# A change to a kernel

A Trainium2 kernel in Tile. Each change is traced through the code before it is run; then its result is given, and at the end why.

## The inputs

From the reference program:

~~~python
D_MODEL = 1024
BATCH = 1
SEQ = 256
DEPTH = 2
GRID_W = 64
CTX_LEN = 256
HEAD_DIM = 128
FNET_GROUPS = 4
FNET_GROUP_DIM = 64
FNET_WIDTH = FNET_GROUPS * FNET_GROUP_DIM
GQA_Q_HEADS = 6
GQA_KV_HEADS = 2
GQA_GROUP = GQA_Q_HEADS // GQA_KV_HEADS
AB_IN_WIDTH = FNET_WIDTH + (GQA_Q_HEADS + 2 * GQA_KV_HEADS) * HEAD_DIM
AB_OUT_WIDTH = FNET_WIDTH + GQA_Q_HEADS * HEAD_DIM
ROPE_THETA = 10000.0
Q_BLOCK = 128
NA_HEADS = 8
NA_WIDTH = NA_HEADS * HEAD_DIM
NA_KH = 8
NA_KW = 16
NA_ROWS_PER_BLOCK = Q_BLOCK // GRID_W
NEG_INF = -1e30
N_EXPERTS = 64
TOP_K = 8
EXPERT_DIM = 256
SHARED_DIM = 256
ROUTE_SCALE = 2.5
MOE_BLOCK = 128
DN_ALPHA = (2 * DEPTH) ** 0.25
DN_BETA = (8 * DEPTH) ** -0.25
N_EVEN = (DEPTH + 1) // 2
N_ODD = DEPTH // 2
LN_EPS = 1e-6
RMS_EPS = 1e-6
kernel_name = "hybrid_fourier_gqa_natten_moe_deepnorm"
_drawn_inputs = setup_inputs
def setup_inputs(seed: int = 0) -> dict:
    key = jax.random.key(seed)
    ks = iter(jax.random.split(key, 32))
    D = D_MODEL
    def nrm(shape, scale):
        return jax.random.normal(next(ks), shape, jnp.float32) * scale
    return {
        "x": nrm((BATCH, SEQ, D), 1.0),
        "c": nrm((BATCH, D), 1.0),
        "ctx": nrm((BATCH, CTX_LEN, D), 1.0),
        "c_ctx": nrm((D,), 1.0),
        "w_mod": nrm((DEPTH, D, 6 * D), 0.5 * D ** -0.5),
        "b_mod": nrm((DEPTH, 6 * D), 0.02),
        "ln1_g": 1.0 + nrm((DEPTH, D), 0.05),
        "ln1_b": nrm((DEPTH, D), 0.02),
        "ln2_g": 1.0 + nrm((DEPTH, D), 0.05),
        "ln2_b": nrm((DEPTH, D), 0.02),
        "ab_w_in": nrm((N_EVEN, D, AB_IN_WIDTH), D ** -0.5),
        "ab_w_fnet": nrm((N_EVEN, FNET_GROUPS, FNET_GROUP_DIM, FNET_GROUP_DIM), FNET_GROUP_DIM ** -0.5),
        "ab_q_norm": 1.0 + nrm((N_EVEN, HEAD_DIM), 0.05),
        "ab_k_norm": 1.0 + nrm((N_EVEN, HEAD_DIM), 0.05),
        "ab_w_out": nrm((N_EVEN, AB_OUT_WIDTH, D), AB_OUT_WIDTH ** -0.5 * DN_BETA),
        "na_w_in": nrm((N_ODD, D, 3 * NA_WIDTH), D ** -0.5),
        "na_rpb": nrm((N_ODD, NA_HEADS, 2 * NA_KH - 1, 2 * NA_KW - 1), 0.5),
        "na_w_out": nrm((N_ODD, NA_WIDTH, D), NA_WIDTH ** -0.5 * DN_BETA),
        "moe_w_router": nrm((DEPTH, D, N_EXPERTS), D ** -0.5),
        "moe_bias": nrm((DEPTH, N_EXPERTS), 0.01),
        "moe_w_gate": nrm((DEPTH, N_EXPERTS, D, EXPERT_DIM), D ** -0.5),
        "moe_w_up": nrm((DEPTH, N_EXPERTS, D, EXPERT_DIM), D ** -0.5),
        "moe_w_down": nrm((DEPTH, N_EXPERTS, EXPERT_DIM, D), EXPERT_DIM ** -0.5 * DN_BETA),
        "sh_w_gate": nrm((DEPTH, D, SHARED_DIM), D ** -0.5),
        "sh_w_up": nrm((DEPTH, D, SHARED_DIM), D ** -0.5),
        "sh_w_down": nrm((DEPTH, SHARED_DIM, D), SHARED_DIM ** -0.5 * DN_BETA),
    }
def setup_inputs(seed=0):
    import zlib
    import numpy as np
    out = dict(_drawn_inputs(seed))
    spreads = {}
    factors = {'ctx': 3.64, 'ab_q_norm': 8.0, 'ab_k_norm': 8.0, 'na_rpb': 8.0}
    for name, (base, spread) in spreads.items():
        noise = np.random.default_rng([zlib.crc32(name.encode()), seed]).standard_normal(out[name].shape)
        drawn = base * np.exp(spread * noise) if base else spread * noise
        out[name] = __import__('jax').numpy.asarray(drawn.astype(out[name].dtype))
    for name, factor in factors.items():
        out[name] = (out[name] * factor).astype(out[name].dtype)
    return out
~~~

## The kernel

This version passes the check below. Parts that the changes do not touch are left out, as marked.

~~~python
import math
from contextlib import ExitStack, nullcontext
from itertools import chain
import numpy as np
import concourse.bass as bass
import concourse.tile as tile
from concourse import mybir
from concourse.bass import ds
from concourse._compat import with_exitstack
F32 = mybir.dt.float32
F32R = mybir.dt.float32r
BF = mybir.dt.bfloat16
I32 = mybir.dt.int32
AF = mybir.ActivationFunctionType
OP = mybir.AluOpType
# ... lines 16 to 18 left out
D = 1024
# ... lines 20 to 22 left out
NJ = 8
# ... lines 24 to 95 left out
def tile_block(ctx: ExitStack, tc: tile.TileContext, I, out):
    nc = tc.nc
    V, A, G, T, S = nc.vector, nc.scalar, nc.gpsimd, nc.tensor, nc.sync
    const = ctx.enter_context(tc.tile_pool(name="const", bufs=1))
    wp = ctx.enter_context(tc.tile_pool(name="wp", bufs=1))
    keep = ctx.enter_context(tc.tile_pool(name="keep", bufs=1))
    pp = ctx.enter_context(tc.tile_pool(name="pp", bufs=8, space=PSUM))
    dp = ctx.enter_context(tc.tile_pool(name="dp", bufs=1, space=DRAM))
    def bank(dt=F32):
        return pp.tile([128, 512], dt, name="bank", tag="bank")
# ... lines 106 to 113 left out
    def k4(shape, name="k4", dt=F32):
        return keep.tile(shape, dt, name=name, tag="k4", bufs=NK4)
    def k2(shape, name="k2", dt=F32):
        return keep.tile(shape, dt, name=name, tag="k2", bufs=5)
    def t8(shape, name="t8", dt=F32R):
        return keep.tile(shape, dt, name=name, tag="t8", bufs=4)
# ... lines 120 to 129 left out
    class Stream:
        def __init__(self, ahead):
            self.items, self.n_load, self.n_work, self.ahead = [], 0, 0, ahead
        def add(self, load, work):
# ... lines 134 to 160 left out
    acc = {}
# ... lines 162 to 168 left out
    G.iota(it, pattern=[[1, 512]], base=-int(FAR), channel_multiplier=0, allow_small_or_imprecise_dtypes=True)
    ib = const.tile([128, 160], BF, name="ib")
    G.iota(ib, pattern=[[1, 160]], base=1, channel_multiplier=0, allow_small_or_imprecise_dtypes=True)
    pid = const.tile([128, 1], F32, name="pid")
    G.iota(pid, pattern=[[1, 1]], base=0, channel_multiplier=1, allow_small_or_imprecise_dtypes=True)
    dif = k2([128, 128], "dif")
    G.iota(dif, pattern=[[1, 128]], base=0, channel_multiplier=-1, allow_small_or_imprecise_dtypes=True)
    ub = const.tile([128, 128], BF, name="ub")
    V.tensor_scalar(ub, dif, 0.0, None, op0=OP.is_gt)
# ... lines 178 to 205 left out
    for l in range(2):
        raw.append(const.tile([128, 7, 2, NJ], F32, name=f"raw{l}"))
        par.append(const.tile([128, 8 + 2 * l, NJ], F32, name=f"par{l}"))
# ... lines 209 to 212 left out
    def busy(n):
        p = bank()
        for _ in range(n):
            T.matmul(p[:, :128], onesf, onesf, start=True, stop=True)
# ... lines 217 to 232 left out
    def mod_columns(l, s, p, wait=False):
        def copy():
            m = k2([128, 512], "mods")
            A.copy(m, p)
            pend_mod.append(lambda: V.reduce_sum(raw[l][:, s // 2, :, (s % 2) * 4:(s % 2) * 4 + 4], group_rows(m), axis=AX.X))
# ... lines 238 to 279 left out
    def mod_stream(st, l, slices, done, alloc=w8, wait=False):
        stt = {}
        def item(s, h):
            def load():
                w = alloc([128, 4, 512])
                S.dma_start(w, mwt[l, :, 4 * h:4 * h + 4, s * 512:s * 512 + 512])
                return w
# ... lines 287 to 294 left out
        def last(w):
# ... lines 296 to 346 left out
    def rsqrt(y, v, t):
        V.tensor_scalar(t.bitcast(I32), v.bitcast(I32), 1, None, op0=OP.arith_shift_right)
        V.tensor_scalar(y.bitcast(I32), t.bitcast(I32), -1.0, float(0x5f3759df - 2 ** 31), op0=OP.mult, op1=OP.add)
        V.tensor_scalar(v, v, 0.5, None, op0=OP.mult)
        for _ in range(3):
            V.tensor_mul(t, y, y)
            V.tensor_mul(t, t, v)
            V.scalar_tensor_tensor(y, t, 1.5, y, op0=OP.subtract, op1=OP.mult)
    class Stats:
        def __init__(self, pool, n, bufs=1):
            self.mv = pool.tile([128, n, 2], F32, name="mv", tag=f"mv{n}", bufs=bufs)
            self.rs = pool.tile([128, 3, n], F32, name="rs", tag=f"rs{n}", bufs=bufs)
            self.pool, self.n = pool, n
        def of(self, xs, root=False):
            for t, x in enumerate(xs):
                st = self.pool.tile([128, 2, 6], F32, name="st", tag="st", bufs=2)
                for k in range(2):
                    V.bn_stats(st[:, k], x[:, k * 512:k * 512 + 512])
                V.bn_aggr(self.mv[:, t], st.rearrange("p a b -> p (a b)"))
            y, v, t = [self.rs[:, k] for k in range(3)]
            V.tensor_scalar(v, self.mv[:, :, 1], EPS, None, op0=OP.add)
            if root:
                A.activation(t, self.mv[:, :, 1], AF.Sqrt, bias=epst)
                V.reciprocal(y, t)
                V.tensor_mul(t, y, y)
                V.scalar_tensor_tensor(t, t, -0.5, v, op0=OP.mult, op1=OP.mult)
                self.last = V.scalar_tensor_tensor(y, t, 1.5, y, op0=OP.add, op1=OP.mult)
            else:
                rsqrt(y, v, t)
            return self
        def __getitem__(self, t):
            return self.mv[:, t, 0:1], self.rs[:, 0, t:t + 1]
    def softmax(p, nk, mixp, scale, bias=None):
# ... lines 380 to 384 left out
        V.tensor_scalar(mx[:, 1:2], mx[:, 0:1], -scale, None, op0=OP.mult)
        A.activation(ps[:, :nk], p[:, :nk], AF.Exp, bias=mx[:, 1:2], scale=scale, accum_out=mx[:, 2:3])
        V.reciprocal(mx[:, 3:4], mx[:, 2:3])
        V.tensor_scalar(ps[:, :nk], ps[:, :nk], mx[:, 3:4], None, op0=OP.mult)
        return ps
    def transpose_P(ps, nk, PT, q0):
# ... lines 391 to 394 left out
        order["PT"] = A.copy(PT[:, :n, q0:q0 + 128], p[:, :nk].rearrange("p (n q) -> p n q", q=128))
    order = {}
    def behind():
        return tc.issue_after(order["PT"].ins) if "PT" in order else nullcontext()
    def w_parts(shape, src, eng=V):
        wh, wl = k4(shape, "wh", F32R), k4(shape, "wl", F32R)
        order["parts"] = split(wh, wl, src, eng)
        return wh, wl
    ready_parts = {}
    def prefetch(w, jj, eng=V):
        if (id(w), jj) not in ready_parts:
            ready_parts[id(w), jj] = w_parts([128, 2, 512], two(w, jj), eng)
    def project(w, out_mm, tick, n=4, eng=V, nxt=None, within=None):
        ps = [bank() for _ in range(n)]
        for jj in range(0, NJ, 2):
            prefetch(w, jj, eng)
            wh, wl = ready_parts.pop((id(w), jj))
            if nxt:
                if jj + 2 < NJ:
                    prefetch(w, jj + 2, eng)
                elif nxt() is not None:
                    prefetch(nxt(), 0, eng)
# ... lines 417 to 424 left out
        def f(p, i, j, wh, wl):
            sl = slice(i * 128, i * 128 + 128)
            mm3(p, h(0, j, sl), h(1, j, sl), wh, wl, j == 0, j == NJ - 1)
        return f
    def channel_major(h, n):
        def f(p, i, j, wh, wl):
            c = slice(i * 128, i * 128 + 128)
            xh, xl = h(0, j, slice(0, n)), h(1, j, slice(0, n))
            mm3(p[:, :n], wh[:, c], wl[:, c], xh, xl, j == 0, j == NJ - 1)
# ... lines 434 to 438 left out
    def w_out_split(store, n, q, w):
        if q == 0:
            store[n] = [halves("wo", F32R) for _ in range(2)]
        hi, lo = [two(o, 2 * q) for o in store[n]]
        split(hi, lo, w, G)
    def mixer_ab(mp, st):
# ... lines 445 to 450 left out
        xt.extend(load_x(t) for t in range(4))
# ... lines 452 to 456 left out
        def mod_quarter(k):
            p = bank()
            for h_, w in enumerate(wm.pop(k)):
                if k == 0:
                    busy((10, 5)[h_])
                mod_mm(p, w.rearrange("p j s n -> p j (s n)"), range(4 * h_, 4 * h_ + 4))
            m = k2([128, 512], "mods")
            with tc.issue_after(order["parts"][0].ins) if k else nullcontext():
                A.copy(m, p)
            def later():
                q = group_rows(m)
                for a in range(2):
                    order["quarter"] = V.reduce_sum(raw[0][:, a, :, 2 * k:2 * k + 2], q[:, :, 2 * a:2 * a + 2], axis=AX.X)
                mod_affine(0, slice(2 * k, 2 * k + 2))
            pend_mod.append(later)
        mod_quarter(0)
        prefetch(ws[2], 0)
        busy(3)
# ... lines 475 to 479 left out
        busy(6)
        gn = mp.tile([128, 2, 128], F32, name="gn")
        for q, nm in enumerate(("ab_q_norm", "ab_k_norm")):
            ap = I[nm][0]
            G.dma_start(gn[:, q], bass.AP(tensor=ap.tensor, offset=ap.offset, ap=[[0, 128], [1, 128]]))
        cs = k2([128, 2, 2, 128], "cs")
        with tc.issue_after(order["quarter"].ins):
            V.memset(cs[:, 0, 0, 0:1], 0.0)
        G.dma_start(cs, I["rope"].rearrange("(t p) k d -> p t k d", p=128))
        cg = k4([128, 2, 2, 2, 128], "cg")
        gsw = gn.rearrange("p q (h a i) -> p q h a i", h=2, a=2)
        for t in range(2):
            G.tensor_mul(cg[:, t, 0], gn, cs[:, t, 0:1].to_broadcast([128, 2, 128]))
            for q in range(2):
                d = cg[:, t, 1, q].rearrange("p (h a i) -> p h a i", h=2, a=2)
                c_ = cs[:, t, 1].rearrange("p (h a i) -> p h a i", h=2, a=2)
                for a in range(2):
                    G.tensor_mul(d[:, :, a], gsw[:, q, :, 1 - a], c_[:, :, a])
# ... lines 498 to 500 left out
        qkT = [k4([128, 2, 512], "qkT") for _ in range(4)]
        vf = [k4([128, 4, 256], "vf") for _ in range(2)]
        def heads(x, s, q, h0):
            n = 2
            x = x.rearrange("p t (h d) -> p t h d", d=128)
            t1, t2 = [k2([128, 2, n, 128], "tt") for _ in range(2)]
            rr = mp.tile([128, 3, 4], F32, name="rr", tag="rr", bufs=6)
            r0, r1, r2 = [rr[:, k, :2 * n] for k in range(3)]
            for t in range(2):
                for k in range(n):
                    A.activation(t1[:, t, k], x[:, t, k], AF.Square, accum_out=rr[:, 1, t * n + k:t * n + k + 1])
            V.tensor_scalar(r1, r1, 1.0 / HD, EPS, op0=OP.mult, op1=OP.add)
# ... lines 513 to 526 left out
            def later():
# ... lines 528 to 531 left out
                A.copy(qkT[h0 // 2][:, :, s * 256:s * 256 + 256], p.rearrange("p (h q) -> p h q", h=2))
            return later
        def part(n, steps, within=None):
# ... lines 535 to 537 left out
            pj = [k4([128, 2, 512], "pj") for _ in range(2)] if nh == 4 else k4([128, 4, 256], "pj")
            xs = pj if nh == 4 else [pj[:, 0:2], pj[:, 2:4]]
            for t in range(4):
                A.copy(xs[t // 2][:, t % 2], ps[t][:, c0:c0 + nh * 128])
                if n == 0:
                    A.copy(vf[0][:, t], ps[t][:, :256])
                elif n == 2:
                    A.copy(vf[1][:, t], ps[t][:, 256:])
            return [lambda k=k, o=o: heads(xs[k][:, :, o * 128:o * 128 + 256], k, int(n == 2), (0, 2, 6)[n] + o)
                    for k in range(2) for o in range(0, nh, 2)]
        def fourier_0():
# ... lines 549 to 554 left out
            for hf in range(2):
                A.activation(bd[64 * hf:64 * hf + 64, :, :, 64 * hf:64 * hf + 64],
# ... lines 557 to 559 left out
        def fourier_a(gp):
            ab[gp] = k4([128, 2, 2, 256], "ab")
            for s in range(2):
# ... lines 563 to 565 left out
                A.copy(ab[gp][:, :, s, :], p.rearrange("p (k n) -> p k n", k=2))
# ... lines 567 to 578 left out
        def attend(h, s, t, ps):
            n = 4 if s == 0 else 2
            if t == 0:
                PTs[0] = k4([128, 4, 256], "PT")
# ... lines 583 to 595 left out
        def attention(extra):
            sms, late = {}, None
            for i in range(len(units) + 3):
# ... lines 599 to 603 left out
                if late:
                    late()
                late = None
                if 2 <= i < len(units) + 2:
                    late = attend(*units[i - 2], sms.pop(i - 2))
# ... lines 609 to 639 left out
        def pre(fs, k, out):
            return lambda: out.append(fs[k]())
# ... lines 642 to 646 left out
        xt.clear()
        l0 = loads(0)
        lq = part(1, steps(l0[0] + [pre(lk, 0, o1)], [pre(lk, 1, o1)] + l0[1], [run(o1, 0)] + l0[2], [run(o1, 1)] + l0[3]))
        yh, yl = [[t8([128, 4, 512], "yT") for _ in range(2)] for _ in range(2)]
        lq[0], lq[1] = (lambda f: lambda: o2.append(f()))(lq[0]), lq[1]
# ... lines 652 to 654 left out
        lq0 = part(0, steps([pre(lq, 1, o2)], [run(o2, 0), pre(lq, 2, o2)], [lambda: next(att), run(o2, 1), pre(lq, 3, o2)],
                            [lambda: next(att), run(o2, 2)]))
        o3.append(lq0[0]())
        o3.append(lq0[1]())
        fc = k4([128, 1024], "fc")
        dft = fc[:, 0:1024].rearrange("p (t n) -> p t n", t=2)
        cw = k4([128, 1024], "cw")
# ... lines 662 to 665 left out
        zero = k4([128, D], "zero")
        G.memset(zero, 0.0)
# ... lines 668 to 670 left out
        G.dma_start(cd, I["dftc"].rearrange("k a b -> a k b"))
        G.dma_start(wf, I["ab_w_fnet"][0].rearrange("g a b -> a g b"))
        G.memset(bd, 0.0)
        ex.update({2: [run(o2, 3)], 5: [fourier_0], 7: [o3[0], o3[1]], 8: [lambda: fourier_a(0)], 10: [lambda: fourier_b(0)],
                   12: [lambda: fourier_a(1)], 14: [lambda: fourier_b(1)]})
        at = [9 + 6 * n + 2 * q - (q > 1) for n in range(2) for q in range(4)]
# ... lines 677 to 679 left out
        def out_split(k):
            w_out_split(wo, k // 4, k % 4, wl_.pop(k))
            if k + 3 < 8:
                out_load(k + 3)
        for k in range(8):
            if k < 3:
                ex.setdefault(5 + k, []).append(lambda k=k: out_load(k))
            ex.setdefault(at[k], []).append(lambda k=k: out_split(k))
        for _ in att:
            pass
        return (lambda q, j, sl: (yh, yl)[q][j // 4][:, j % 4, sl]), wo
    na = {}
    def preload_na():
        W = I["na_w_in"][0].rearrange("(j p) n -> p j n", p=128)
        def load(c):
            w = halves()
            for h in range(2):
# ... lines 697 to 713 stand in the diff
        st = Stream(2)
        mod_stream(st, 1, range(6, 12), mod_rows,
                   lambda shape: mp.tile(shape, F32, name="mh", tag="mh", bufs=2))
        bt = []
        for t in range(2):
            b = w8([128, 8, 256], name="bias")
            S.dma_start(b, I["na_bias"][t])
            bt.append(b)
# ... lines 722 to 727 left out
        def fill(n, steps):
            steps = iter(steps)
            tick = lambda: next(steps)()
            qT[n] = k4([128, 4, 256], "qT")
            ps = project(na[n], channel_major(h, 256), tick, nxt=lambda: na[2 + n])
            del na[n]
            for i in range(4):
                A.activation(qT[n][:, i], ps[i][:, :256], AF.Copy, scale=SCALE)
            kv[n] = [w8([128, 4, 512], "kv") for _ in range(2)]
            ps = project(na[2 + n], channel_major(h, 512), tick, nxt=lambda: na[4 + n])
            del na[2 + n]
            for i in range(4):
                A.copy(kv[n][0][:, i], ps[i])
            if n == 0:
                na[3] = load(3)
            ps = project(na[4 + n], token_major(h), tick, nxt=lambda: na.get(1))
            del na[4 + n]
            for i in range(4):
                A.copy(kv[n][1][:, i], ps[i])
            if n == 0:
                na[5] = load(5)
# ... lines 749 to 753 left out
        def attend(n, hh, t, ps):
            PT = k4([128, 4, 128], "PT")
            transpose_P(ps, 512, PT, 0)
            def later():
# ... lines 758 to 761 left out
                A.copy(yT[n][:, hh, t * 128:t * 128 + 128], p[:, :128])
            return later
        def attention(units):
            sms, late = {}, None
            for i in range(len(units) + 3):
                if i < len(units):
                    with behind():
                        sms[i] = score(*units[i])
                if late:
                    late()
                late = None
# ... lines 773 to 789 stand in the diff
            for s, jj in a:
                turn(s, jj)
        tail = lambda: next(g, None)
        with tc.issue_after(last[0].ins), tc.issue_after(last[1].ins):
            fill(0, [lambda: turns((0, 2), (0, 3)), lambda: None, lambda: turns((1, 0), (1, 1)),
                     lambda: turns((1, 2), (1, 3))] + [st.tick] * 8)
        del xt[2:]
        yT.extend(k4([128, 4, 256], "yT") for _ in range(2))
# ... lines 798 to 801 left out
        for _ in g:
            pass
# ... lines 804 to 810 left out
        for n in range(2):
            wo.append(halves())
# ... lines 813 to 820 left out
        order.clear()
# ... lines 822 to 826 left out
        def out_of(t, mp, mid):
            pools.append(mp)
# ... lines 829 to 834 left out
            for i, a_ in enumerate(todo):
                if i == 4:
                    mid()
# ... lines 838 to 840 left out
                if 1 < i < 6:
                    with tc.issue_after(order_rows[1].ins):
                        next(aff, None)
            if t:
                for c_ in (kv, qT, bt, yT, wo):
                    c_.clear()
            return pos_.pop(t)
        return out_of
    def norm_h2(l, t, ps, rw_, mp):
        g1, A2, B2, lg, lb = rw_
        if l == 0 and t < 3:
            xt.append(load_x(t + 1))
        x = xt[t]
        for n in range(2):
# ... lines 855 to 857 left out
            V.scalar_tensor_tensor(x[:, sl], x[:, sl], ALPHA, tmp, op0=OP.mult, op1=OP.add)
        mu, rs = Stats(mp, 1, 2).of([x])[0]
        hp = t8([128, NJ, 128], "hp", F32) if l == 0 and t == 3 else k4([128, NJ, 128], "hp")
        hv, bv = hp.rearrange("t j p -> t p j"), B2.rearrange("t (p j) -> t p j", j=NJ)
        for n in range(2 if l == 0 else 1):
            sl, pl_ = (slice(n * 512, n * 512 + 512), slice(n * 64, n * 64 + 64)) if l == 0 else (slice(0, D), slice(0, 128))
            h2 = ps[n] if l == 0 else k4([128, D], "h2")
            V.scalar_tensor_tensor(h2, x[:, sl], mu, A2[:, sl], op0=OP.subtract, op1=OP.mult)
            last = V.scalar_tensor_tensor(hv[:, pl_], h2.rearrange("t (p j) -> t p j", j=NJ), rs, bv[:, pl_],
                                          op0=OP.mult, op1=OP.add)
        G.dma_start(h2d[t * 128:t * 128 + 128, :], hp.rearrange("t j p -> t (j p)"))
        def affine():
            with tc.issue_after(last.ins):
                V.scalar_tensor_tensor(x, x, mu, lg, op0=OP.subtract, op1=OP.mult)
                V.scalar_tensor_tensor(x, x, rs, lb, op0=OP.mult, op1=OP.add)
            if l == 0:
                G.dma_start(xd[t * 128:t * 128 + 128, :], x)
        return hp, affine
    def transpose_h2(hp):
        hT = k4([128, NJ, 128], "h2T")
        for q in range(2):
            p = bank()
            for j in range(4):
                T.transpose(p[:, j * 128:j * 128 + 128], hp[:, q * 4 + j], ident)
            A.copy(hT[:, q * 4:q * 4 + 4], p.rearrange("p (j q) -> p j q", j=4))
# ... lines 883 to 889 stand in the diff
        def load_gu(e, hs=(0, 1)):
            w = [w8([128, NJ, FF]) for _ in hs]
            for h, o in zip(hs, w):
                S.dma_start(o, I[("moe_w_gate", "moe_w_up")[h]][l, e].rearrange("o (p j) n -> p (o j) n", j=NJ))
            return w
        def load_dn(d_ap, tile=w8):
            w = tile([128, 2, D])
            S.dma_start(w, d_ap.rearrange("o (p j) n -> p (o j) n", j=2))
            return w
        def expert_dn(c, e):
# ... lines 900 to 902 left out
            wd = [k4([128, D], "dn"), mp.tile([128, D], F32, name="dnx")]
# ... lines 904 to 907 left out
        def experts(cs):
# ... lines 909 to 912 left out
            for h in range(2):
                for c, e in zip(new, es):
                    have[c][0].extend(load_gu(e, (h,)))
            for c, e in zip(new, es):
                have[c][1] = early.pop(c, None) or expert_dn(c, e)
# ... lines 918 to 926 left out
        for nm in ("sh_w_gate", "sh_w_up"):
            w = w8([128, NJ, FF])
            S.dma_start(w, I[nm][l].rearrange("(p j) n -> p j n", j=NJ))
            sh.append(w)
# ... lines 931 to 934 left out
        def route(t, hp):
            if l and t:
                busy(4)
            h2T.append(transpose_h2(hp))
            if l:
                h2p[t] = [k4([128, NJ, 128], "h2p", F32R) for _ in range(2)]
                A.copy(h2p[t][0], hp)
                G.tensor_sub(h2p[t][1], hp, h2p[t][0].bitcast(F32))
# ... lines 943 to 947 left out
            A.activation(sg, p[:, :NE], AF.Sigmoid)
# ... lines 949 to 956 left out
            V.scalar_tensor_tensor(sg, sg, 1.0, M[:, t], op0=OP.mult, op1=OP.mult, accum_out=ss[:, 0:1])
            V.reciprocal(ss[:, 1:2], ss[:, 0:1])
            V.tensor_scalar(sg, sg, ss[:, 1:2], RSCALE, op0=OP.mult, op1=OP.mult)
# ... lines 960 to 962 left out
        def route_T(t):
            p = bank()
            T.transpose(p[:NE, :128], sgs.pop(t), ident)
            A.copy(wT[:, t], p[:NE, :128])
# ... lines 967 to 972 left out
        G.memset(wt, 0.0)
        for t in range(nt):
            V.tensor_copy(wt[:, t, :NE, 3], pid.to_broadcast([128, NE]))
            G.memset(wt[:, t, :NE, 4], t * 128.0 - FAR)
        def running(dst, m, lo=0, hi=NE):
# ... lines 978 to 983 left out
            V.scalar_tensor_tensor(dst[:, :, lo:hi], p[:, :nt * NE].rearrange("p (t e) -> p t e", t=nt)[:, :, lo:hi],
                                   1.0, m[:, :, lo:hi], op0=OP.add, op1=OP.mult)
# ... lines 986 to 990 left out
        def ranks():
# ... lines 992 to 995 left out
            V.scalar_tensor_tensor(rk[:, 0:1], p[:NE, 0:1], rkc[l][:, 0:1], rkc[l][:, 1:2], op0=OP.mult, op1=OP.add)
# ... lines 997 to 1028 left out
        def token_index(i_, t_, e_):
            V.tensor_scalar(e_, t_, 0.0, pid[:t_.shape[0]], op0=OP.is_equal, op1=OP.mult)
            V.scalar_tensor_tensor(i_, t_, FAR, e_, op0=OP.add, op1=OP.add)
        def slot_info(sl, w_, t_, i_):
            V.reduce_sum(w_, sl[:, :, 0:3], axis=AX.X)
            V.tensor_add(t_, sl[:, :, 3], sl[:, :, 4])
            if l:
                V.tensor_scalar(i_, t_, FAR, None, op0=OP.add)
# ... lines 1037 to 1045 left out
        def slots(j0, j1):
# ... lines 1047 to 1049 left out
            def marks(j):
                ohs[j] = []
                for t in range(nt):
# ... lines 1053 to 1056 left out
                    ohs[j].append(oh)
# ... lines 1058 to 1069 left out
            for j in range(j0, j1):
# ... lines 1071 to 1076 left out
                for t, oh in enumerate(ohs.pop(j)):
# ... lines 1078 to 1088 left out
        def act(p, w):
            a = mp.tile([128, FF], F32, name="a", tag="k1", bufs=4)
            s = mp.tile([128, FF], F32, name="s", tag="k1", bufs=4)
            order["act"] = A.activation(s, p[:, :FF], AF.Silu)
            V.scalar_tensor_tensor(a, s, w, p[:, FF:], op0=OP.mult, op1=OP.mult)
            return a
        def act_sigmoid(p):
            a = mp.tile([128, FF], F32, name="a", tag="k1", bufs=4)
            s = mp.tile([128, FF], F32, name="s", tag="k1", bufs=4)
            A.activation(s, p[:, :FF], AF.Sigmoid)
# ... lines 1099 to 1101 left out
        def act_T(a, passes):
# ... lines 1103 to 1106 left out
            if passes == 4:
                aT = mp.tile([128, 2, 128], F32, name="aT", tag="k1", bufs=4)
                A.copy(aT, src)
# ... lines 1110 to 1115 left out
        def segments(segs):
# ... lines 1117 to 1119 left out
            for k, (c, lane, m, off) in enumerate(segs):
                w = 2 if all(sg_[1] % 2 == 0 and sg_[2] % 2 == 0 for sg_ in segs) else 1
                for i in range(lane, lane + m, w):
                    out.append((k, slice(32 * i, 32 * (i + w)), {"tile_position": (0, 32 * i)}))
            return out
        def gate_up(xT, ws, segs, mid=lambda: None):
            p = bank()
            for q in range(2):
# ... lines 1128 to 1131 left out
                if q == 0:
                    mid()
            return p
        def down(aT, ws, segs):
            ps = []
            for n in range(2):
# ... lines 1138 to 1143 left out
                ps.append(p)
            return ps
        def gu_parts(w, k):
            shape = [128, 4, FF]
            if k == 2:
                p = t8([128, 2] + shape[1:], "parts")
                wh, wl = p[:, 0], p[:, 1]
            else:
                wh, wl = k4(shape, "wh", F32R), k4(shape, "wl", F32R)
# ... lines 1153 to 1163 left out
        def down3(aT, w):
            ps = [bank(), bank()]
            for j in range(2):
                wh, wl = w_parts([128, D], w[1][:, j, :], V)
# ... lines 1168 to 1171 left out
        def shared_expert(t):
# ... lines 1173 to 1180 left out
            if l and t == 0:
                busy(6)
            aT = act_T(a, 4)
            yield
            acc[t] = k4([128, D], f"acc{t}")
            for n, p in enumerate(down(aT, [shared], [0])):
                V.tensor_copy(acc[t][:, n * 512:n * 512 + 512], p)
            yield
        if l == 0:
            xgs = [k4([128, D], f"xg{i}") for i in range(2)]
            for x in xgs:
                V.memset(x, 0.0)
        def both(xs, j0, xT):
            for k in range(2):
# ... lines 1195 to 1206 stand in the diff
                    return V.tensor_add(acc[t][:, r], acc[t][:, r], p)
                tmp = k2([128, 512], "tmp")
                V.tensor_mul(tmp, p, g2s[0][:, r])
                (G if l and r.start else V).tensor_add(xt[t][:, r], xt[t][:, r], tmp)
            return add_x
        def add_g2(t, r, p):
            V.tensor_add(xt[t][:, r], xt[t][:, r], p)
        def gather(x, idx_col):
            G.indirect_dma_start(out=x, out_offset=None, in_=h2d[:n2, :],
                                 in_offset=bass.IndirectOffsetOnAxis(ap=idx_col, axis=0),
                                 bounds_check=n2 - 1, oob_is_err=False)
        def slots_T(x, passes):
            if passes == 3:
                xT = [k4([128, NJ, 128], "xT", F32R) for _ in range(2)]
            else:
                xT = k4([128, NJ, 128], "xT")
            parts = [lambda j, sl, x=x: x[:, j, sl] for x in (xT if passes == 3 else [xT])]
            yield parts if passes == 3 else parts[0]
            for q in range(2):
# ... lines 1226 to 1231 left out
                else:
                    A.copy(xT[:, q * 4:q * 4 + 4], src)
                yield
        def gather_mm(j0):
# ... lines 1236 to 1242 left out
            xT = [k4([128, 4, 256], "xT") for _ in range(2)]
            n = len(two) * 128
            yield xT
            for q in range(4):
# ... lines 1247 to 1253 left out
                A.copy(xT[q // 2][:, q % 2 * 2:q % 2 * 2 + 2, :n],
# ... lines 1255 to 1261 left out
        def place(ps, t_col, times=None, ss=None):
            yy = t8([128, 2, D], "yy")
# ... lines 1264 to 1271 left out
        def send(j, ps):
            y = t8([128, D], "yd", F32)
            A.copy(y[:, :512], ps[0])
            V.tensor_copy(y[:, 512:], ps[1])
            for k, (c, lane, m, off) in enumerate(jobs[j]):
                i_ = (idx2 if k else idx)[:32 * m, j:j + 1]
                G.indirect_dma_start(out=accd[k][:, :], out_offset=bass.IndirectOffsetOnAxis(ap=i_, axis=0),
                                     in_=y[32 * lane:32 * (lane + m)], in_offset=None, compute_op=OP.add)
        def fetch(t):
            for a in accd:
                y = k4([128, D], "ad")
                G.dma_start(y, a[t * 128:t * 128 + 128, :])
                V.tensor_add(acc[t], acc[t], y)
        add = {0: lambda t, r, p: V.tensor_add(acc[t][:, r], acc[t][:, r], p)}
        def scatter(grp, order=[(t, n) for t in range(nt) for n in range(2)]):
            for t, n in order:
# ... lines 1288 to 1293 left out
                add[0](t, r, p)
# ... lines 1295 to 1299 left out
        def overflow():
# ... lines 1301 to 1315 left out
            V.tensor_scalar(rk[:, 4:5], p[:NE, 0:1], -FAR, None, op0=OP.add)
# ... lines 1317 to 1329 left out
            V.tensor_scalar(nbase, it[:, :MAXB], FAR, None, op0=OP.add)
            V.tensor_sub(nbase, nbase, p[:, 128:128 + MAXB])
            V.tensor_scalar(nbase, nbase, 128.0, None, op0=OP.mult)
            yield
        def root_table():
            with tc.issue_after(order["act"].ins):
                A.activation(warm, epst, AF.Sqrt)
        def last_job(j, sc, g2, add_x):
# ... lines 1338 to 1340 left out
            for h in range(2):
                for w, e in zip(wgu, es):
                    w.extend(load_gu(e, (h,)))
            wd = [w8([128, 2, D]) for _ in es]
# ... lines 1345 to 1348 left out
            xT = xs.pop(j)
            ss = tokens(tok[:, j:j + 1])
            def two_pieces():
                next(sc)
                next(sc)
            p = gate_up(xT, [[w] for w in wgu], segs, two_pieces)
            for _ in sc:
                pass
# ... lines 1357 to 1359 left out
            add[0] = add_g2
            for _ in scatter([place(ps, None, g2, ss)], [(t, n) for n in range(2) for t in range(nt)]):
                pass
            add[0] = add_x
        def overflow_blocks():
            n_blk = nc.values_load(nbk[0:1, 0:1], min_val=0, max_val=MAXB)
            with tc.For_i(0, n_blk) as i:
# ... lines 1367 to 1372 left out
                V.tensor_scalar(pc, opos[:, :, r].rearrange("p t o -> p (t o)"), nbase[:, ds(i, 1)], None,
                                op0=OP.subtract)
                wc = mp.tile([128, nt, 5], BF, name="wc", tag="wc")
                V.tensor_copy(wc, wt[:, :, r, :].rearrange("p t o k -> p t (o k)"))
                p = bank()
                for t in range(nt):
                    oh = mp.tile([128, 128], BF, name="oh", tag="oh", bufs=2 * nt)
                    V.tensor_scalar(oh, ib[:, :128], pc[:, t:t + 1], None, op0=OP.is_equal)
                    T.matmul(p[:, :5], oh, wc[:, t, :], start=t == 0, stop=t == nt - 1)
                w1 = mp.tile([128, 1], F32, name="w1", tag="w1")
                t1 = mp.tile([128, 1], F32, name="tk1", tag="tk1")
                i1 = mp.tile([128, 1], I32, name="i1", tag="i1")
# ... lines 1385 to 1391 stand in the diff
                xT = next(tr)
                for _ in tr:
                    pass
                p = gate_up(xT, [w], [0])
                for _ in scatter([place(down(act_mul(p, w1, 4), [w], [0]), t1)]):
                    pass
                stats()
        passes = []
        for sg_ in jobs:
            passes.append(3 if l == 0 and len(sg_) == 1 and len(passes) > 2 else 4)
        grp, sc = [], iter(())
        over = overflow()
        LA = 3 if l == 0 else 2
        with tc.manual_schedule(engines={mybir.EngineType.SP, mybir.EngineType.PE}):
            hps, h2p, have = {}, {}, {}
            def static(c):
                have[c] = [load_gu(slice(c, c + 1)), load_dn(I["moe_w_down"][l, c:c + 1], lambda shape: t8(shape, "dn", F32))]
# ... lines 1409 to 1413 left out
            def route_step(t):
                if t not in routes:
                    routes[t] = route(t, hps.pop(t))
                next(routes[t])
            lag = 2 if l == 0 else 1
            if l == 0:
                xt.append(load_x(0))
            for t in range(nt):
                if t % 2 == 0:
                    rw_ = [modrow(l, nm, t // 2) for nm in ("g1", "A2", "B2")] + lgb
                ps = out_of(t, mp, (lambda: route_step(t - lag)) if t >= lag else lambda: None)
# ... lines 1425 to 1446 left out
            if l == 0:
# ... lines 1448 to 1471 left out
                for _ in tr:
                    pass
                next(rank)
                sh_step(3)
            else:
# ... lines 1477 to 1490 left out
                for _ in gm:
                    pass
# ... lines 1493 to 1495 left out
            for j in range(njob - l):
# ... lines 1497 to 1500 left out
                if j == njob - 1:
                    g2s = [modrow(l, "g2", s) for s in range(nt // 2)]
                    for t in range(nt):
                        xt[t] = k4([128, D], f"xr{t}")
                        S.dma_start(xt[t], xd[t * 128:t * 128 + 128, :])
# ... lines 1506 to 1509 left out
                xT = xs.pop(j)
# ... lines 1511 to 1513 left out
                if j == njob - 1:
                    for _ in sc:
                        pass
                    pre()
                p = pre_p.pop(j, None) or (gate_up3(xT, ws[0]) if passes[j] == 3 else gate_up(xT, ws, segs))
                if l and j == 0:
                    pre_p[1] = gate_up(xs[1], [have[sg_[0]] for sg_ in jobs[1]], jobs[1])
                a = act(p, wsl[:, j:j + 1])
# ... lines 1522 to 1527 stand in the diff
                        sh_step(1)
                        slots_until(3)
                        gm = gather_mm(2)
                        both(xs, 2, next(gm))
                        for _ in gm:
                            pass
                        experts((NS, NS + 1))
                        pre_p[2] = gate_up(xs[2], [have[sg_[0]] for sg_ in jobs[2]], jobs[2])
# ... lines 1536 to 1544 left out
                for _ in range(n_piece // 2):
                    next(sc, None)
# ... lines 1547 to 1551 left out
                for _ in range(n_piece - n_piece // 2):
                    next(sc, None)
                ps = down3(aT, ws[0]) if passes[j] == 3 else down(aT, ws, segs)
                if j == 0:
                    for _ in rank:
                        pass
# ... lines 1558 to 1564 left out
                if l and j == njob - 2:
                    for _ in sc:
                        pass
                    add_x = add[0] = fold(g2s)
                if j in sent:
                    send(j, ps)
                else:
                    grp.append(place(ps, tok[:, j:j + 1]))
# ... lines 1573 to 1575 left out
                if len(grp) >= n_grp or j >= njob - 2:
                    for _ in sc:
                        pass
                    sc, grp = scatter(grp), []
            if l:
                last_job(njob - 1, sc, g2s[0], add_x)
                stats()
            else:
# ... lines 1584 to 1599 stand in the diff
        g2c.clear()
    def normalize(st, xs):
        for t, x in enumerate(xs):
            mu, rs = st[t]
            V.tensor_scalar(x, x, mu, rs, op0=OP.subtract, op1=OP.mult)
    def ln2_affine0():
        lg, lb = rows(I["ln2_g"][0], 128), rows(I["ln2_b"][0], 128)
        yield
        for t in range(2):
            V.tensor_mul(xt[t], xt[t], lg)
            yield
            V.tensor_add(xt[t], xt[t], lb)
            yield
    def finish1(st, lg, lb):
        def part(t, r):
            mu, rs = st[t]
            x = xt[t][:, r]
            V.scalar_tensor_tensor(x, x, mu, lg[:, r], op0=OP.subtract, op1=OP.mult)
            return V.scalar_tensor_tensor(x, x, rs, lb[:, r], op0=OP.mult, op1=OP.add)
        nm = const.tile([128, 1], F32, name="nm1")
        mu, rs = st[1]
        x = xt[1][:, 512:]
        V.tensor_scalar(nm, mu, rs, -1.0, op0=OP.mult, op1=OP.mult)
        A.activation(x, x, AF.Identity, bias=nm, scale=rs)
        G.tensor_mul(x, x, lg[:, 512:])
        G.tensor_add(x, x, lb[:, 512:])
        with tc.issue_after(part(0, slice(0, D)).ins):
            S.dma_start(out[0, 0:128, :], xt[0])
            part(1, slice(0, 512))
        S.dma_start(out[0, 128:256, :], xt[1])
    st = Stream(3)
    xt = []
    mix0 = ExitStack()
    mp = mix0.enter_context(tc.tile_pool(name="mix0", bufs=1))
# ... lines 1634 to 1637 left out
    def out0(t, mp, mid):
        ps = [bank(), bank()]
        sl = slice(t * 128, t * 128 + 128)
        for j in range(NJ):
            if j == 6:
                mid()
            for n in range(2):
                mm3(ps[n], yT(0, j, sl), yT(1, j, sl), row(wo[n][0], j), row(wo[n][1], j), j == 0, j == NJ - 1)
# ... lines 1646 to 1652 stand in the diff
    with tc.tile_pool(name="moe1", bufs=1) as mp:
        st, lgb = moe(1, out1, 2, mp)
        finish1(st, *lgb)
def _shape_constants():
    c = {}
    for l, pl in enumerate(PLANS):
        cols = np.zeros((128, 2, NE), np.float32)
        cols[:, 0] = pl.rank
# ... lines 1661 to 1663 left out
        for j, segs in enumerate(pl.jobs):
            c0 = min(s[0] for s in segs)
            for col, lane, n, _ in segs:
# ... lines 1667 to 1686 left out
def _head(a):
    h = np.zeros((128, 384), np.float32)
    h[:, 0:128] = np.eye(128)
    for l, parts in enumerate(([a["c"][0], a["c_ctx"], a["b_mod"][0], a["ln1_g"][0], a["ln1_b"][0]],
                               [a["b_mod"][1], a["ln1_g"][1], a["ln1_b"][1], a["ln2_g"][0], a["ln2_b"][0]])):
        h[:80, 128 + l * 128:256 + l * 128] = np.concatenate(parts).reshape(80, 128)
    return h
def _bias_layout(rpb):
# ... lines 1695 to 1699 left out
    rs = np.clip(qr - kh // 2, 0, rows - kh)
    cs = np.clip(qc - kw // 2, 0, cols - kw)
    ok = ((qr[None, :] >= rs[:, None]) & (qr[None, :] < rs[:, None] + kh)
# ... lines 1703 to 1709 left out
def kernel(**inputs):
# ... lines 1711 to 1717 left out
    arrays, I = {}, {}
    for n, a in host.items():
        arrays[f"in_{n}_dram"] = a
        I[n] = nc.dram_tensor(f"in_{n}_dram", a.shape, mybir.dt.from_np(a.dtype), kind="ExternalInput").ap()
    out = nc.dram_tensor("out_0_dram", (1, NTOK, D), F32, kind="ExternalOutput").ap()
# ... lines 1723 to 1726 left out
~~~

## The check

Each version is built for the chip and then run in the instruction-level simulator with its race detector on. The run must end, and the outputs must be finite and agree with the reference within bounds. A version can fail by a data race, a semaphore race, a deadlock, NaN or inf, wrong values, a read of memory that it has not written, or a refusal by the build. The simulator fills memory that was never written with NaN and refuses most reads of bytes that still belong to an earlier tile. Tile gives a tile its slot at its first write; tiles of one tag take their slots in the order in which the code first writes them, while other ready work may be reordered; a deadlock over slots is found when the kernel is built.

## Change 1, to the kernel above

~~~diff
--- before.py
+++ after.py
@@ -697,17 +697,18 @@
                 S.dma_start(w[h], W[:, 4 * h:4 * h + 4, c * 512:c * 512 + 512])
             return w
         na["load"] = load
+        na[0] = load(0)
         m = [halves() for _ in range(2)]
         for s in range(2):
             for h in range(2):
                 S.dma_start(m[s][h], mwt[1, :, 4 * h:4 * h + 4, 2048 + s * 512:2560 + s * 512])
-        na[0] = load(0)
         na["mod"] = m
     def mods_na():
         m = na.pop("mod")
         for s in range(2):
             mod_slice(1, 4 + s, m[s])
         mod_flush()
+        busy(14)
     def mixer_na(mp):
         load = na.pop("load")
         na[2], na[4], na[1] = load(2), load(4), load(1)
@@ -773,17 +774,15 @@
                 if 2 <= i < len(units) + 2:
                     late = attend(*units[i - 2], sms.pop(i - 2))
                 yield
-        busy(3)
         for jj in range(2):
             last = turn(0, jj)
-        busy(3)
-        prefetch(na[0], 0)
+        busy(10)
         with tc.issue_after(last[0].ins), tc.issue_after(last[1].ins):
-            fold_ctx()
             prefetch(na[0], 2)
             prefetch(na[0], 4, G)
-        with tc.issue_after(last[1].ins):
-            normalize(Stats(mp, 2).of(xt[2:]), xt[2:])
+        with tc.issue_after(order["parts"][1].ins):
+            fold_ctx()
+            normalize(Stats(mp, 2).of(xt[2:], True), xt[2:])
         order.clear()
         g = attention([(0, hh, t) for hh in range(4) for t in range(2)])
         def turns(*a):
@@ -883,7 +882,7 @@
         return hT
     h2d = dp.tile([512, D], F32, name="h2d")
     xd = dp.tile([512, D], F32, name="xd")
-    def moe(l, out_of, nt, mp, pre=lambda: None, post=lambda: None):
+    def moe(l, out_of, nt, mp, pre=lambda: None, mid=lambda: None, post=lambda: None):
         n2 = nt * 128
         pl = PLANS[l]
         NS = pl.ahead
@@ -1195,12 +1194,18 @@
                 xs[j0 + k] = lambda j, sl, k=k: xT[j // 4][:, j % 4, k * 128 + sl.start:k * 128 + sl.stop]
         after = []
         x_stats = Stats(mp, 2)
+        xn = []
         def stats():
             x_stats.of(xt[0:2], True)
+            if l == 0:
+                xn.extend(k4([128, D], "xn") for _ in range(2 - len(xn)))
+                for t in range(2):
+                    mu, rs = x_stats[t]
+                    order["xn"] = V.tensor_scalar(xn[t], xt[t], mu, rs, op0=OP.subtract, op1=OP.mult)
         def fold(g2s):
             for t in range(2):
                 V.tensor_mul(acc[t], acc[t], g2s[0])
-                V.tensor_add(xt[t], xt[t], acc[t])
+                order["fold"] = V.tensor_add(xt[t], xt[t], acc[t])
             g2c.extend(g2s[1:])
             def add_x(t, r, p):
                 if t > 1:
@@ -1385,7 +1390,7 @@
                 sl1 = mp.tile([128, 1, 5], F32, name="sl1", tag="sl1")
                 V.tensor_copy(sl1[:, 0], p[:, :5])
                 slot_info(sl1, w1, t1, i1)
-                x1 = k4([128, D], "x1")
+                x1 = t8([128, D], "x1", F32)
                 V.memset(x1, 0.0)
                 gather(x1, i1)
                 tr = slots_T(x1, 4)
@@ -1522,6 +1527,8 @@
                 if j == njob - 1:
                     root_table()
                     add[0] = fold(g2s)
+                    with tc.issue_after(order["fold"].ins):
+                        mid()
                 if l:
                     if j == 0:
                         next(rank)
@@ -1584,16 +1591,23 @@
                 for _ in range(4):
                     next(sc)
                 stats()
-                with tc.issue_after(x_stats.last.ins):
-                    for _ in sc:
-                        pass
+                add_x = add[0]
+                add[0] = lambda t, r, p: late.append(lambda: V.tensor_add(acc[t][:, r], acc[t][:, r], p))
+                for _ in sc:
+                    pass
+                add[0] = add_x
             if l:
                 after.extend(spread(lnc[:, k]) for k in range(2))
             post()
         overflow_blocks()
+        if l == 0:
+            xt[:2] = xn
         return x_stats, after
-    g2c = []
+    g2c, late = [], []
     def fold_ctx():
+        for f in late:
+            f()
+        late.clear()
         for t in (2, 3):
             V.tensor_mul(acc[t], acc[t], g2c[0])
             V.tensor_add(xt[t], xt[t], acc[t])
@@ -1646,7 +1660,7 @@
         return ps
     mix0.close()
     with tc.tile_pool(name="moe0", bufs=1) as mp:
-        normalize(moe(0, out0, 4, mp, preload_na, mods_na)[0], xt[:2])
+        moe(0, out0, 4, mp, preload_na, lambda: prefetch(na[0], 0), mods_na)
     with tc.tile_pool(name="mix1", bufs=1) as mp:
         with tc.manual_schedule(engines={mybir.EngineType.SP, mybir.EngineType.PE}):
             out1 = mixer_na(mp)
~~~

### Trace

1. The diff, hunk by hunk.
- `preload_na`: `na[0] = load(0)` moves ahead of the `m` loads. Same `halves()` tiles.
- `mods_na`: adds `busy(14)`, one more tile of tag "bank".
- `mixer_na`: two `busy(3)` become one `busy(10)`. `prefetch(na[0], 0)` goes. `fold_ctx()` moves after two prefetches. The context stats use `root=True`.
- `moe` gains `mid`.
- `stats()` at l == 0 allocates two k4 tiles `xn` and writes normalized `xt` into them. `fold` records `order["fold"]`.
- Overflow loop: `x1` moves from tag "k4" to tag "t8".
- Last job: `mid()` runs after `fold`.
- Layer-0 tail: the remaining scatter pieces are no longer added at once. Their PSUM tiles are captured in `late`. `xt[:2] = xn`. `fold_ctx` runs `late`.
- Call site: `normalize` is removed, and `mid` is `prefetch(na[0], 0)`.

2. `preload_na` and `mid`. At `j == njob - 1`, `pre()` runs before `mid()`, so `na[0]` exists. `ready_parts` is keyed by `(id(w), jj)`, and `na[0]` stays referenced until `del na[n]`, so `project` pops the same entry. `wh` and `wl` take two k4 slots, held until `fill(0, ...)`. `order["parts"]` is set again by `prefetch(na[0], 4, G)` just before its new reader. `[0]` is indexed in `mod_quarter`; a second entry depends on `split`, which is left out.

3. `xn`. The first `stats()` allocates `2 - 0 = 2` tiles. The call inside `For_i` allocates `2 - 2 = 0` and rewrites them from the updated `xt`. Are they written when the loop makes no trip? The call after the four `next(sc)` writes both, so the data exists for any trip count. `xt[t]` is no longer normalized in place, so `add_x` in the loop keeps adding to raw values. The operands are SBUF fp32 with two fp32 pointer scalars, legal on VectorE.

4. `x1` on "t8". `[128, 1024]` fp32 is 4096 bytes per partition, below the 8192 of `yy` at `[128, 2, D]`, so slots do not grow. `x1` is last read by `slots_T`, before `place` writes `yy`, so one trip needs at most two of the 4 slots. `V.memset(x1, 0.0)` writes it before `gather`. The k4 count across the loop gains `wh`, `wl` and two `xn` and loses `x1`; `NK4` is left out, so no sum can be formed.

5. `root=True` on `xt[2:]`. This path writes `v = var + EPS`, then `y = 1/sqrt(var + epst)`, and one Newton step `y*(1.5 - 0.5*v*y*y)`. It gives a positive reciprocal root. Each of `y`, `v` and `t` is written before it is read, and `epst` is read as a bias in the same form in `moe`.

6. The deferred scatter. The default order is `[(t, n) for t in range(nt) for n in range(2)]` with nt = 4, which gives 8 pieces. Four `next(sc)` cover tokens 0 and 1 if each piece yields once; the yield line is left out. The remaining pieces are (2,0), (2,1), (3,0) and (3,1). Each calls `add[0](t, r, p)`, and the lambda binds `t`, `r` and `p` as arguments, so nothing binds late. Each `p` is added over 512 columns; its allocation is left out, but `bank()` is the only PSUM allocator printed, and `pp` has 8 slots, which is all 8 banks. So 4 banks are written before the loop and first read in `fold_ctx`, after `overflow_blocks()`. That leaves 8 - 4 = 4 slots for `post()`, the loop and the start of `mixer_na`.

7. Values under deferral. In the loop `add[0]` is `add_x` again, and its `t > 1` branch adds into `acc[t]`. The late adds also add into `acc[2]` and `acc[3]`, before `V.tensor_mul(acc[t], acc[t], g2c[0])`. Only the summation order changes. Each late add has one PSUM input. The Trainium skill, "PSUM — Partial Sum Buffer", states that a VectorE instruction may take at most one tensor input from PSUM, and this meets it.

8. `post()` with 4 free slots. `mods_na` runs two `mod_slice` calls, `mod_flush` and `busy(14)`. `mod_columns` copies each `p` with `A.copy(m, p)`, and the `busy` bank has only writers. None of these readers depends on the late adds, so each slot comes back.

9. Loop body with 4 free slots. The tiles in order:
- one bank for `p[:, :5]`, freed by `V.tensor_copy(sl1[:, 0], ...)`;
- two for `slots_T` (q = 0, 1), each freed by `A.copy`;
- one for `gate_up`;
- one for the activation transpose;
- two for `down`, read by `place`;
- eight scatter pieces, each freed by its `add_x`.

The widest point is `down`'s pair plus at most the gate bank and the transpose bank, which is 4 and fits. Every release depends only on work inside the body. A first, middle and last trip use the same static slots. Matmuls into other banks leave the four held banks alone, since the same PSUM page limits what a starting matmul clears to its own bank. How the builder places tiles that stay live across `For_i` is not in the printed lines; SBUF tiles such as `acc` cross it through the same pool mechanism.

10. `mixer_na` before the late adds. On PE, `turn(0, 0)`, `turn(0, 1)` and `busy(10)` are written before `fold_ctx`. The body of `turn` is left out. Its readers are written before the late adds and cannot depend on them. The first large demand is `ps = [bank() for _ in range(n)]` with n = 4 in `fill(0, ...)`, traced after `fold_ctx`; at most it waits for the adds. Can the adds wait on `fill`? They sit under `tc.issue_after(order["parts"][1].ins)`, but that is the GpSimd half of the split of `na[0]` part 4 (`prefetch(na[0], 4, G)`), and `issue_after` adds edges only on that instruction's own engine, so the VectorE adds get none from it. If k4 were full until `project` freed `wh` and `wl`, the first `project` matmuls could still start on the 4 free banks and release them. No cycle follows from the printed lines.

11. Removed pieces. `tc.issue_after(x_stats.last.ins)` and the old `issue_after(last[1].ins)` carried issue-order edges only; the data edges come from tile accesses. The removed `normalize` is replaced by `xn`, and `xt[:2] = xn` points `turn` and `ln2_affine0` at it. The old `xt[0]` and `xt[1]` are released after their last read in `stats()`.

12. Weighing. No printed line gives a certain fault. Two possible faults rank first. One is a slot deadlock at build, from 4 held banks or from the net 3 extra k4 tiles across the loop. The other is a refusal over tiles live across `For_i` or across the exit of `moe0`, though the held tiles belong to `pp` and `keep`. The riskiest new access is the late `V.tensor_add(acc[t][:, r], acc[t][:, r], p)`. It is closed by `for f in late: f()` running before the gate multiply, with a peak of 4 banks in the body against 4 free. The forecast is a pass, with deadlock the main alternative.

Verdict before the run: it passes the check (chance of passing: 66 in 100).

### Result

The version deadlocked.

~~~text
DeadlockException: Deadlock detected!
Tile bank_9471 (needed by I-9429, BassTileLoopBlock from kernel.py::1371) is waiting for a slot of tag 'bank' (without tag= or offset=, a tile's tag is its name) of pool 'pp' (bufs=8); only 4 of that tag's slots are held (by bank_9353, bank_9356, bank_9359, bank_9362), but this control-flow block can't start until as many are free as its body uses.
If the tiles on a line above must be live at the same time, raise bufs= for their tag or give some of them another tag.
  line 1737, in kernel: with tile.TileContext(nc) as tc:
~~~

## Trying a fix

The message says that `BassTileLoopBlock` I-9429 needs `bank_9471` but may not start until as many slots of tag 'bank' are free as its body uses. Of `bufs=8`, four are held by `bank_9353`, `bank_9356`, `bank_9359` and `bank_9362`. These are very likely the pieces for tokens 2 and 3, whose adds the new `late.append` postpones. Only `fold_ctx` runs them, and it is called in `mixer_na`, after `overflow_blocks()`. The loop waits for the slots, and the adds that release them are written behind the loop. Step 9 counted slots as they recycle inside the body, but the block claims its whole use at entry, so four free slots are too few. The repair tried here reads the banks before the loop. Running `late` between `post()` and `overflow_blocks()` does so without new tiles and keeps the adds behind `stats()` and `mods_na`.

~~~diff
--- before.py
+++ after.py
@@ -1600,4 +1600,7 @@
                 after.extend(spread(lnc[:, k]) for k in range(2))
             post()
+            for f in late:
+                f()
+            late.clear()
         overflow_blocks()
         if l == 0:
@@ -1606,7 +1609,4 @@
     g2c, late = [], []
     def fold_ctx():
-        for f in late:
-            f()
-        late.clear()
         for t in (2, 3):
             V.tensor_mul(acc[t], acc[t], g2c[0])
~~~

The four adds now precede the loop, so their banks can be released and all 8 slots can serve the block. `post()` needs likely three banks while four are held, and its readers do not depend on the adds. The adds still precede the gate multiply in `fold_ctx`, and layer 1 finds `late` empty. The remaining risk is a second slot shortage at the loop, on 'k4' or 't8', which the printed lines cannot exclude; the message names only 'bank'. A pass is likely. Chance of passing: 84 in 100.

The patched version passed the check.

The run confirms that emptying the four banks before `overflow_blocks()` is enough for the block to start and for values to agree; the patched version was not run on a chip. It cures the fault and gives up holding these banks across the loop into `mixer_na`. "keeps the adds behind" holds in written order alone: no `issue_after` binds them. The tie to tokens 2 and 3 and the three banks of `post()` were guesses at left-out lines.

## Why change 1 failed

The rule that decides comes from the message: a control-flow block whose body itself allocates all the tiles of a tag that it uses starts only when as many slots of that tag are free as its body uses, whatever order its tiles are released in inside. Here the loop waits for slots whose readers are written after it and add into `acc[2]` and `acc[3]`, as the loop's own `add_x` does, so they cannot run ahead of it and no order of the instructions exists.

The same loop stands in the kernel before the change. There `for _ in sc: pass`, under `tc.issue_after(x_stats.last.ins)`, ran the adds before the loop, so no scatter piece held a bank at its entry.

On a chip. The build stops while the instructions are being ordered, so no program exists and nothing reaches a chip.

The trace in hindsight. Step 9 went wrong: "The widest point is `down`'s pair plus at most the gate bank and the transpose bank, which is 4 and fits." It assumed that a `For_i` body needs only its peak of live banks, as straight-line code does. The step's own list, which rests in part on left-out lines, gives 1 + 2 + 1 + 1 + 2 + 8 = 15 bank tiles in the body, against the 4 free slots that step 6 counted. What the block asks for is not the 15 itself, since the same loop builds with 8 slots in the kernel before the change and in the patched version, but it is more than 4.

Step 12 named a slot deadlock from 4 held banks and kept it as the main alternative, but its forecast of a pass leaned on the same count, "a peak of 4 banks in the body against 4 free". Its other suspicions were the extra k4 tiles and tiles live across `For_i` or the exit of `moe0`. The `xn` tiles and the `wh` and `wl` of `mid()` still cross both in the patched version, which passes, so neither stopped the check.

To carry over. When a change moves the last read of a tile, in SBUF or PSUM, to after a control-flow block whose body itself allocates all the tiles of the same tag that it uses, do not compare the slots left free at the block's entry with the body's peak of live tiles alone: the builder starts the block only when as many slots are free as its body uses, and a body that allocates more tiles of that tag than its peak may use more slots, up to all of the tag's.
